# A change to a kernel

A Trainium2 kernel in raw Bass. Each change is traced through the code before it is run; then its result is given, and at the end why.

## The inputs

From the reference program:

~~~python
D_MODEL = 1024
BATCH = 1
SEQ = 512
DEPTH = 1
CHUNK = 64
HEAD_DIM = 64
SB_HEADS = 8
FOX_HEADS = 8
SB_WIDTH = SB_HEADS * HEAD_DIM
FOX_WIDTH = FOX_HEADS * HEAD_DIM
MIX_WIDTH = SB_WIDTH + FOX_WIDTH
FFN_HIDDEN = 2816
Q_BLOCK = 128
N_SUBLAYERS = 3
EPS = 1e-6
IN_COLS = 3 * SB_WIDTH + 4 * FOX_WIDTH + FOX_HEADS
kernel_name = 'hybrid_stickbreak_forgetting_macaron_block'
_drawn_inputs = setup_inputs
def setup_inputs(seed: int = 0) -> dict:
    key = jax.random.key(seed)
    ks = jax.random.split(key, 24)
    f32 = jnp.float32
    def nrm(k, shape, s):
        return jax.random.normal(k, shape, f32) * s
    def gain(k, shape):
        return 1.0 + 0.05 * jax.random.normal(k, shape, f32)
    d = D_MODEL
    return {
        'x': jax.random.normal(ks[0], (BATCH, SEQ, d), f32),
        'c': jax.random.normal(ks[1], (BATCH, d), f32),
        'w_ada': nrm(ks[2], (DEPTH, d, 3 * N_SUBLAYERS * d), 0.5 * d ** -0.5),
        'b_ada': nrm(ks[3], (DEPTH, 3 * N_SUBLAYERS * d), 0.02),
        'g_ffn1': gain(ks[4], (DEPTH, d)),
        'w_ffn1_up': nrm(ks[5], (DEPTH, d, 2 * FFN_HIDDEN), d ** -0.5),
        'w_ffn1_down': nrm(ks[6], (DEPTH, FFN_HIDDEN, d), FFN_HIDDEN ** -0.5),
        'g_mix': gain(ks[7], (DEPTH, d)),
        'w_in': nrm(ks[8], (DEPTH, d, IN_COLS), d ** -0.5),
        'b_forget': 2.0 + 0.5 * jax.random.normal(ks[9], (DEPTH, FOX_HEADS), f32),
        'g_fox_q': gain(ks[10], (DEPTH, HEAD_DIM)),
        'g_fox_k': gain(ks[11], (DEPTH, HEAD_DIM)),
        'g_sb_out': gain(ks[12], (DEPTH, SB_WIDTH)),
        'g_fox_out': gain(ks[13], (DEPTH, FOX_WIDTH)),
        'w_out': nrm(ks[14], (DEPTH, MIX_WIDTH, d), MIX_WIDTH ** -0.5),
        'g_ffn2': gain(ks[15], (DEPTH, d)),
        'w_ffn2_up': nrm(ks[16], (DEPTH, d, 2 * FFN_HIDDEN), d ** -0.5),
        'w_ffn2_down': nrm(ks[17], (DEPTH, FFN_HIDDEN, d), FFN_HIDDEN ** -0.5),
        'g_final': gain(ks[18], (d,)),
    }
def setup_inputs(seed=0):
    import zlib
    import numpy as np
    out = dict(_drawn_inputs(seed))
    spreads = {}
    factors = {'g_ffn1': 7.599,
     'g_mix': 3.992,
     'g_fox_q': 8.0,
     'g_fox_k': 8.0,
     'g_sb_out': 27.889,
     'g_fox_out': 42.478,
     'g_ffn2': 7.903}
    for name, (base, spread) in spreads.items():
        noise = np.random.default_rng([zlib.crc32(name.encode()), seed]).standard_normal(out[name].shape)
        drawn = base * np.exp(spread * noise) if base else spread * noise
        out[name] = __import__('jax').numpy.asarray(drawn.astype(out[name].dtype))
    for name, factor in factors.items():
        out[name] = (out[name] * factor).astype(out[name].dtype)
    return out
~~~

## The kernel

This version passes the check below. Parts that the changes do not touch are left out, as marked.

~~~python
from contextlib import ExitStack
import concourse.bass as bass
from concourse import mybir
ALU = mybir.AluOpType
ACT = mybir.ActivationFunctionType
F32 = mybir.dt.float32
F32R = mybir.dt.float32r
BF16 = mybir.dt.bfloat16
AX_X = mybir.AxisListType.X
EXP_LN_SET = "natural_log_exp_and_others"
P = 128
SEQ = 512
TB = SEQ // P
D = 1024
KC = D // P
FFN = 2816
FC = FFN // P
# ... lines 18 to 20 left out
EPS = 1e-6
# ... lines 22 to 27 left out
P1, P5, P2, P6, P7, P4, P3 = range(7)
# ... lines 29 to 55 left out
HALF = SEQ // 2
# ... lines 57 to 59 left out
DOWN_PIECES = tuple((name, *source, half, add) for name, first, second in (
    (S1, (0, 1), (1, 1)), (S2, (0, 0), (S1, None)), (S3, (0, 0), (0, 1)), (S4, (1, 0), (S2, None)))
    for add, source in enumerate((first, second)) for half in range(2))
# ... lines 63 to 139 left out
        c, part, half = queue[0]
# ... lines 141 to 191 left out
        before = units[p - 1] if p else None
# ... lines 193 to 255 left out
):
    ctx = ExitStack()
    with ctx:
# ... lines 259 to 295 left out
        small = keep("small", [P, 32])
# ... lines 297 to 309 left out
        ada_w = at("ada_w", [P, 2, D], F32, region + 2 * FC * SEQ * 4)
        ada_acc = at("ada_acc", [P, D], F32, region + 2 * FC * SEQ * 4 + 2 * D * 4)
        xr_nat = at("xr_nat", [P, TB, D], F32, region)
        x_nat = at("x_nat", [P, TB, D], F32, region + TB * D * 4)
        xr = at("xr", [P, KC, SEQ], F32, region + TB * D * 4)
        scale_line = at("scale_line", [P, 2, SEQ], F32, region + 2 * FC * SEQ * 4 + 3 * D * 4)
        vecs = at("vecs", [P, P], F32, region + 109056)
        ada_first = at("ada_first", [P, 4, KC, SEQ], F32, region + 2 * TB * D * 4)
        w2_hi = at("w2_hi", [P, SPLIT, WS], F32R, region)
        w2_lo = at("w2_lo", [P, SPLIT, WS], F32R, region + SPLIT * WS * 4)
        KB = 1024
# ... lines 321 to 347 left out
        y = at("y", [P, TB, D], F32, h_offset + 16 * KB)
        gfin_row = at("gfin_row", [P, D], F32, region + 22 * KB + 5632)
# ... lines 350 to 356 left out
        v_hi = keep("v_hi", [P, 2, 2 * TB, 3, HD], F32R)
        v_lo = keep("v_lo", [P, 2, 2 * TB, 3, HD], F32R)
# ... lines 359 to 386 left out
        assert region + 2 * FC * SEQ * 4 + 3 * D * 4 <= beyond + 3 * SEQ * 4
        w_sums = nc.dram_tensor("w_sums", (4 * SEQ, (FC - SEVEN0) * P), F32).ap()
        d_sums = nc.dram_tensor("d_sums", (4, K_HALF * P, SEQ), F32).ap()
        bank = [ctx.enter_context(nc.psum_tensor(f"bank{i}", [P, SEQ], F32)) for i in range(8)]
# ... lines 391 to 401 left out
        x_in = [sem(f"x_in{tb}") for tb in range(TB)]
        w_in_sem = [sem(f"w_loaded{i}") for i in range(RAW)]
        ada_in = [sem("ada_loaded0"), sem("ada_loaded1")]
        gfin_in = sem("gfin_in")
# ... lines 406 to 409 left out
        x_turned = sem("x_turned")
        x_upd, sq_done, sq_added = sem("x_upd"), sem("sq_done"), sem("sq_added")
# ... lines 412 to 414 left out
        silu_done, hid_f32, hid_hi_done, hid_done = (
            sem("silu_done"), sem("hid_f32"), sem("hid_hi_done"), sem("hid_done"))
# ... lines 417 to 440 left out
        t_sum, out_kept = sem("t_sum"), sem("out_kept")
        y_first, ms_half = sem("y_first"), sem("ms_half")
# ... lines 443 to 449 left out
        ssq_done, ms_done, fln_done, frstd_done, y_done, stored = (
            sem("ssq_done"), sem("ms_done"), sem("fln_done"), sem("frstd_done"), sem("y_done"), sem("stored"))
# ... lines 452 to 487 left out
        def k_made(j):
            if j >= SBJ:
                return nrm_hi, norm_of("k", j) + 1
            ci = [c for c, chunk in enumerate(CHUNKS) if chunk[0:2] == ("k", j)][0]
            until = STEPS.index(("evac", ci))
            return chunk_hi, 1 + sum({"v": 2, "q": 1, "k": 1, "g": 0}[CHUNKS[step[1]][0]]
                                     for step in STEPS[:until] if step[0] == "evac")
        def z_read(unit):
            return (d_ready, unit + 1) if unit < 5 * SBJ else (max_done, unit - 5 * SBJ + 1)
        def side(h):
            return slice(h * HALF, (h + 1) * HALF)
        def uses(f, q):
            return T_UP2 + 4 * (f - 1) + (2, 1, 3, 4)[q]
        def parts(f, n):
            return 3 * (f - SEVEN0) + n
        def half_of(buf, n, width=HALF):
            return buf[:, n * width:(n + 1) * width]
        kept_g1, kept_g2 = half_of(tmp_a[:, 0, :], 0), half_of(tmp_a[:, 0, :], 1)
        kept_c12, kept_c21 = half_of(tmp_a[:, 1, :], 0), half_of(tmp_a[:, 1, :], 1)
        def bank_of(f, what):
            return {"first": (0, 1), "sixth": (6, 3), "fifth": (7, 2)}[what][f % 2]
        def sum_of(f, what):
            return half_of(bank[bank_of(f, what)], 0)
        hid11, hid12, hid21, hid22 = (hid[:, k * K_HALF:(k + 1) * K_HALF, n * HALF:(n + 1) * HALF]
                              for k in range(2) for n in range(2))
        moving = {P1: hid11, P5: hid11, P2: hid21, P6: hid11, P7: hid12, P4: hid21, P3: hid22}
        t_made = {P5: 3, P6: 6, P7: 9, P4: 12}
        bank_set = {P1: (4, 5), P2: (4, 5), P5: (0, 7), P3: (0, 7), P6: (6, 1), P7: (6, 1), P4: (6, 1)}
# ... lines 516 to 522 stand in the diff
            return 3 * KC + sum(len(parts) for _, parts, _ in SETS[:s]) + (s > 2)
        def last_added(n):
            return added(len(SETS)) + n
        def chunk_done(i, n):
# ... lines 527 to 533 stand in the diff
                n += step[0] in ("stat", "decay")
                if step == until:
                    return n
        block = ctx.enter_context(nc.Block())
        @block.gpsimd
        def _(pool):
            g = nc.gpsimd
            made = [0]
            def link(ins):
                made[0] += 1
                ins.then_inc(consts, 1)
                pool.wait_ge(consts, made[0])
            def select(buf, compare, fill, base, width):
                link(g.affine_select(out=buf[:], in_=buf[:], compare_op=compare, fill=fill, base=base,
                                     pattern=[[-1, width]], channel_multiplier=1))
            for buf in (ident, ident_bf):
                link(g.memset(buf[:], 0.0))
                select(buf, ALU.not_equal, 1.0, 0, P)
            assert made[0] == N_IDENT
            for buf in (mask_strict, mask_causal, pair_mean, rowsel_f):
                link(g.memset(buf[:], 0.0))
            link(g.memset(ones[:], 1.0))
            select(mask_strict, ALU.is_gt, NEG, 0, P)
            select(mask_causal, ALU.is_ge, NEG, 0, P)
            for h in range(2):
                link(g.memset(pair_mean[h * HD:(h + 1) * HD, h * HD:(h + 1) * HD], 1.0 / HD))
            for base in (0, -32):
                select(rowsel_f, ALU.not_equal, 1.0, base, JOBS)
# ... lines 562 to 571 left out
            gate_a, gate_b = w_rows[0:SEQ, c0:FFN], w_rows[SEQ:D, c0:FFN]
            up_a, up_b = w_rows[0:SEQ, FFN + c0:2 * FFN], w_rows[SEQ:D, FFN + c0:2 * FFN]
# ... lines 574 to 579 left out
            def one_piece(dst, src, add):
# ... lines 581 to 584 left out
                if add:
                    ins = g.dma_start(dst, src, accum_op=ALU.add, max_dma_last_dim=2 * width)
# ... lines 587 to 605 left out
            def down_piece(name, k_half, c_half, half, add):
# ... lines 607 to 614 left out
                if add:
                    ins = g.dma_start(dst, src, accum_op=ALU.add, max_dma_last_dim=2048)
# ... lines 617 to 662 left out
        def _(sp):
            def load_w(t, slot, dst, src):
                sp.wait_ge(w_lo_done, t - RAW + 1)
                sp.dma_start(dst, src).then_inc(w_in_sem[slot], 16)
# ... lines 667 to 670 left out
            def load_up_first(n):
                c0 = n // 2 * P + n % 2 * FFN
                sp.dma_start(tile8(w_raw, n), up_v[0][:, :, c0:c0 + P]).then_inc(w_in_sem[n], 16)
            def load_ada(block, k):
                sp.wait_ge(ada_mul, KC * block + k - 1)
                sp.dma_start(ada_w[:, k % 2, :], ada_v[:, k, bass.ds(block * D, D)]).then_inc(ada_in[k % 2], 16)
            def load_pair(p, n):
                c0 = (p < 2) * D + p % 2 * SEQ
                sp.dma_start(ada_first[:, p, 2 * n:2 * n + 2, :], ada_v[:, 2 * n:2 * n + 2, c0:c0 + SEQ])\
# ... lines 680 to 683 left out
            for tb in range(TB):
                sp.dma_start(x_nat[:, tb, :], x[0, tb * P:(tb + 1) * P, :]).then_inc(x_in[tb], 16)
# ... lines 686 to 695 left out
            sp.dma_start(b_f[:], b_forget.rearrange("o h -> h o")).then_inc(fbias_in, 16)
            sp.dma_start(wf_raw[:], in_v[:, :, 7 * 512:7 * 512 + JOBS]).then_inc(wf_in, 16)
            sp.wait_ge(ada_mul, 2 * KC)
            with sp.Fori(0, UP_BLOCKS) as i:
# ... lines 700 to 704 left out
            with sp.Fori(0, 2) as i:
# ... lines 706 to 721 left out
            with sp.Fori(0, KC // RAW) as i:
# ... lines 723 to 727 left out
            def load_seven(f, q):
                n = f - SEVEN0
                if n == 0:
                    sp.wait_ge(w_used, T_UP2)
                elif n == 1:
                    sp.wait_ge(w_lo_done, T_UP2 + RAW)
                elif n == 2:
                    sp.wait_ge(w_used, T_UP2 + 4)
                else:
                    sp.wait_ge(w_used, uses(f - 3, q))
                if n == 0 and q == 1:
                    sp.wait_ge(sums_made, 16 * (N_PIECES + N_BEFORE))
# ... lines 740 to 745 left out
                sp.dma_start(up_raw[n % 3][q][:].rearrange("p (k n) -> p k n", n=P), src).then_inc(up_in[n % 3][q], 16)
            for f in range(SEVEN0, FC):
                for q in range(4):
                    load_seven(f, q)
            def load_down(t):
                i, n = divmod(t, 4)
                if t < 2:
                    sp.wait_ge(w_used, uses(FC - 3, 3))
                elif t < 4:
                    sp.wait_ge(w_used, uses(FC - 1, (0, 2)[t - 2]))
                elif t < D_RAW:
                    sp.wait_ge(w_used, T_DOWN2)
                    sp.wait_ge(hid_f32, 2 * FC)
                else:
                    sp.wait_ge(w_used, T_DOWN2 + t - D_RAW + 1)
                if i in (P1, P2, P4):
                    k_half, c_half = {P1: (0, 0), P2: (1, 0), P4: (1, 1)}[i]
                    k = k_half * K_HALF
                    src = down_v[1][:, k:k + K_HALF, c_half * SEQ + n * P:c_half * SEQ + (n + 1) * P]
                else:
                    name = {P5: S1, P6: S2, P7: S3, P3: S4}[i]
                    if n == 0:
                        sp.wait_ge(sums_made, 16 * (N_PIECES + {S1: 4, S2: 8, S3: 12, S4: 16}[name]))
                    src = d_sums[name].rearrange("(k p) n -> p k n", p=P)[:, :, n * P:(n + 1) * P]
                sp.dma_start(d_raw[t % D_RAW][:], src).then_inc(down_in[t % D_RAW], 16)
            for t in range(N_DOWN):
                load_down(t)
                if t == D_RAW:
                    sp.wait_ge(w_used, T_DOWN2)
# ... lines 775 to 781 stand in the diff
                sp.wait_ge(y_done, tb + 1)
                sp.dma_start(out[0, tb * P:(tb + 1) * P, 0:512], y[:, tb, 0:512]).then_inc(stored, 16)
            sp.wait_ge(stored, 16 * 6)
        @block.tensor
        def _(pe):
            mm = nc.tensor.matmul
            def three(dst, wh, wl, xh, xl, start, stop, skip=False):
                mm(dst, wh, xh, start=start, stop=False, skip_group_check=skip)
                mm(dst, wh, xl, start=False, stop=False, skip_group_check=skip)
                return mm(dst, wl, xh, start=False, stop=stop, skip_group_check=skip)
            def split_ready(t):
                pe.wait_ge(w_lo_done, t + 1)
            def scale_row(p, k):
                if k % 2 == 0:
                    pe.wait_ge(piece_in[p][k // 2], 16)
                last = mm(bank[4 + p][:], cond[:, k:k + 1].broadcast_to([P, P]), ada_first[:, p, k, :],
                          start=k == 0, stop=k == KC - 1)
                if k == KC - 1:
                    last.then_inc(row_up, 1)
            def scale_rest_row():
                pe.wait_ge(scale_rest, KC - ON_PE[SCALE_A])
                mm(bank[4 + SCALE_A][:], ones[:, 0:1].broadcast_to([P, P]), ada_acc[:, SEQ:2 * SEQ],
                   start=False, stop=True).then_inc(row_up, 1)
            def scale_columns(p):
                pe.wait_ge(row_kept, p + 1)
                for j in range(4):
                    last = mm(bank[7 - 3 * p][:, j:j + 1], scale_line[0:1, p, j * P:(j + 1) * P], ones[0:1, :],
# ... lines 809 to 827 left out
            def turn_x(k):
                if k >= 4:
                    pe.wait_ge(x_upd, k - 3)
                for tb in range(TB):
# ... lines 832 to 835 left out
                    if k == 0 and tb < TB - 1:
                        warm(3)
                last.then_inc(x_turned, 1)
            def turn_xr(k):
                if 3 <= k < KC - 1:
                    pe.wait_ge(x_upd, k + 2)
                elif k == KC - 1:
                    pe.wait_ge(xr_ready, 4)
                for tb in range(TB):
# ... lines 845 to 905 left out
            def up_pair(base, f, j, hid0):
                for half in range(2):
                    split_ready(base + 2 * f + half)
                    if half == 0:
                        pe.wait_ge(hid_f32, hid0 + f - 1)
# ... lines 911 to 928 left out
            for n in range(KC - 1):
                pe.wait_ge(x_upd, n + KC - 1)
# ... lines 931 to 940 left out
            pe.wait_ge(x_upd, n + KC - 1)
# ... lines 942 to 997 left out
            for step in STEPS:
                kind = step[0]
                if kind == "proj":
# ... lines 1001 to 1013 left out
                    if what == "v":
                        part = t - first_tile
                        for kk in range(2 * half, 2 * half + 2):
                            k = 4 * part + kk
                            for tb in range(TB):
# ... lines 1019 to 1084 left out
                elif kind == "values":
# ... lines 1086 to 1094 left out
                    for kb in range(TB):
                        q0 = min(kb, 2)
                        blocks = slice(3 * kb + q0, 3 * kb + TB)
                        vh, vl = (v[:, slot, 2 * kb + pl, h:h + 2, :] for v in (v_hi, v_lo))
                        ph, pl_ = (p[:, h, blocks, :] for p in (pt_hi, pt_lo))
                        last = three(bank[6][:, q0 * P:], vh, vl, ph, pl_, h == 0 and kb == 0,
                                     h == 1 and kb == TB - 1)
# ... lines 1102 to 1121 left out
            for n in range(4, KC - 1):
                pe.wait_ge(x_upd, 2 * KC + (n - 4 if n < 6 else n - 2) + 1)
# ... lines 1124 to 1129 left out
            pe.wait_ge(x_upd, 2 * KC + n - 1)
# ... lines 1131 to 1170 left out
            for f in range(SEVEN0, FC):
# ... lines 1172 to 1183 left out
                elif n == 1:
                    pe.wait_ge(hid_f32, FC + 2)
                else:
                    pe.wait_ge(c21_done, n - 1)
                product(sixth, f, 1, 0, *c_t2, True).then_inc(part_done, 1)
                if n == 0:
                    pe.wait_ge(combo_done, 2)
                elif n >= 2:
                    pe.wait_ge(c12_done, n - 1)
                product(fifth, f, 1, 1, *c_t1, True).then_inc(w_used, 1)
                pe.wait_ge(p1_done, n + 1)
                product(first, f, 0, 1, *b21, False).then_inc(w_used, 1)
                split_ready(t + 2)
                if n == 0:
                    pe.wait_ge(combo_done, 3)
                pe.wait_ge(u_done, n + 1)
                product(sixth, f, 2, 0, *c_t3, False).then_inc(part_done, 1)
                pe.wait_ge(p5_done, n + 1)
                product(fifth, f, 2, 1, *b22, False).then_inc(w_used, 1)
                split_ready(t + 3)
                if n == 0:
                    pe.wait_ge(combo_done, 4)
                pe.wait_ge(c22_part, n + 1)
                product(sixth, f, 3, 0, *c_t4, False).then_inc(w_used, 1)
            def down_chunk(i, n):
                dst = product_bank(i, n)
                opens = i in (P1, P5, P6) and n % 2 == 0 or (i, n) == (P3, 3)
                if i in (P2, P7, P4, P3):
                    pe.wait_ge(out_kept, evacuated({P2: 1, P7: 4, P4: 5, P3: 2}[i], (n | 1) + 1))
# ... lines 1213 to 1219 stand in the diff
                    if n == 0 and k in (0, 4, 8):
                        pe.wait_ge(hid_done, FC + 3 * i + k // 4 + 1)
                    last = three(dst, d_hi[t % D_HI][:, k, :], d_lo[t % D_RAW][:, k, :], x_hi[i % 2][:, k, :],
                                 x_lo[i % 2][:, k, :], opens and k == 0, k == K_HALF - 1, skip=True)
                    if (i, n, k) == (P3, 3, 5):
                        pe.wait_ge(x_upd, last_added(3))
                        for tb in range(2, TB):
                            turn_out(tb, 0, range(2, 3))
                last.then_inc(w_used, 1)
            def turn_out(tb, half, chunks):
                for b in chunks:
                    last = nc.tensor.transpose(turn_place(tb, half)[:, b * P:(b + 1) * P],
                                               xT[:, 4 * half + b, tb * P:(tb + 1) * P], ident[:])
                last.then_inc(x_turned, 1)
            for i in (P1, P5, P2, P6):
                for n in range(4):
                    down_chunk(i, n)
            pe.wait_ge(x_upd, added(4))
            for tb in range(2):
                turn_out(tb, 0, range(4))
            for i in (P7, P4):
# ... lines 1241 to 1252 stand in the diff
            down_chunk(P3, 3)
            pe.wait_ge(x_upd, last_added(4))
            pe.wait_ge(ssq_done, 8)
            for tb in range(2, TB):
                turn_out(tb, 0, range(3, 4))
        @block.scalar
        def _(act):
            a = nc.scalar.activation
            def split_hi(t, slot=None, raw=None, used=None):
                s = t % SPLIT if slot is None else slot
                r = t % RAW if raw is None else raw
                act.wait_ge(w_in_sem[r], landed(t, r))
                if used is not None:
                    act.wait_ge(w_used, used + 1)
                else:
                    act.wait_ge(w_used, t - SPLIT + 1)
                a(w_hi[:, s, :], w_raw[:, r, :], ACT.Copy).then_inc(w_hi_done, 1)
            def down_high(t):
                act.wait_ge(down_in[t % D_RAW], 16 * (t // D_RAW + (2 if t % D_RAW < 4 else 1)))
                if t in (1, 2):
                    act.wait_ge(w_used, uses(FC - 1, 2 * t - 2))
                elif t in (3, 4):
                    act.wait_ge(w_used, T_DOWN2)
                    act.wait_ge(hid_f32, 2 * FC)
                elif t >= D_HI:
                    act.wait_ge(w_used, T_DOWN2 + t - D_HI + 1)
                a(d_hi[t % D_HI][:], d_raw[t % D_RAW][:], ACT.Copy).then_inc(w_hi_done, 1)
            def keep_out(s, n):
# ... lines 1281 to 1283 left out
                if s >= 2:
                    act.wait_ge(x_upd, added(s - 1))
                a(out_part[s % 2][:, n, :], product_bank(i, n), ACT.Copy,
                  scale=(gate if sign > 0 else amp)[:, k0 + n:k0 + n + 1]).then_inc(out_kept, 1)
                if (s, n) == (2, 3):
                    a(last_fifth[:], product_bank(i, n), ACT.Copy, scale=amp[:, n:n + 1]).then_inc(out_kept, 1)
            def moving_high(i, j):
                k0, k1 = K_GROUPS[j]
                if i == P1:
                    act.wait_ge(hid_f32, FC + k1)
# ... lines 1294 to 1301 left out
                a(x_hi[i % 2][:, k0:k1, :], moving[i][:, k0:k1, :], ACT.Copy, scale=-1.0 if i == P3 else 1.0)\
# ... lines 1303 to 1311 left out
            def square_nat(tb):
                act.wait_ge(x_in[tb], 16)
                a((tmp_a if tb % 2 == 0 else tmp_b)[:].rearrange("p b n -> p (b n)"), x_nat[:, tb, :], ACT.Square,
                  accum_out=small[:, 16 + tb:17 + tb]).then_inc(nat_sq, 1)
            def keep_x(k):
                act.wait_ge(x_turned, k + 1)
                a(xT[:, k, :], bank[k % 4][:], ACT.Copy).then_inc(x_upd, 1)
            for tb in range(TB):
# ... lines 1320 to 1322 left out
            act.wait_ge(nat_sq, TB)
            a(small[:, 20:24], small[:, 16:20], ACT.Ln, bias=EPS, scale=1.0 / D).then_inc(nat_ln, 1)
            act.wait_ge(nat_ln, 1)
            a(small[:, 20:24], small[:, 20:24], ACT.Exp, scale=-0.5).then_inc(nat_rstd, 1)
# ... lines 1327 to 1363 left out
            def silu_left(f):
                act.wait_ge(w_used, uses(f, 0))
                act.wait_ge(hid_f32, FC + f)
# ... lines 1367 to 1373 left out
            def keep_xr(k):
                act.wait_ge(xr_turned, k + 1)
                if k == 0:
                    act.wait_ge(x_turned, KC)
# ... lines 1378 to 1409 left out
            def hidden_high(f, j, hid0):
                act.wait_ge(hid_f32, hid0 + f + 1)
# ... lines 1412 to 1433 left out
            for n in range(KC - 1):
                for part in range(3):
                    t = T_DOWN1 + 3 * n + part
                    if part == 2:
                        act.wait_ge(x_upd, n + KC + 1)
# ... lines 1439 to 1448 left out
            def side_square(s, h):
                act.wait_ge(*((x_left, s), (x_upd, (s + 1) * KC))[h])
                act.wait_ge(sq_added, (KC + 1) * (s - 1) + KC)
                a(tmp_a[:, 1, side(h)], xT[:, KC - 1, side(h)], ACT.Square).then_inc((sq_left, sq_done)[h], 1)
            def side_rstd(s, h, b):
                act.wait_ge((sum_left, sum_done)[h], s)
                a(rstd[:, side(h)], bank[b][:, 0:HALF], ACT.Ln, bias=EPS, scale=1.0 / D).then_inc((ln_left, ln_done)[h], 1)
# ... lines 1456 to 1484 left out
            for step in STEPS:
# ... lines 1486 to 1548 left out
                elif kind == "stat":
# ... lines 1550 to 1554 left out
                    a(rstd[:], bank[7][:], ACT.Ln, bias=EPS).then_inc(stat_read, 1)
# ... lines 1556 to 1594 left out
                elif kind == "prep":
# ... lines 1596 to 1600 left out
                    for s, (h, i, c0) in enumerate(UNITS[u]):
                        seg = buf[:, c0:c0 + (i + 1) * P]
                        last = a(seg, seg, ACT.Exp, bias=small[:, 4 * (unit % 2) + s:4 * (unit % 2) + s + 1],
                                 accum_out=small[:, 8 + 4 * (unit % 2) + s:9 + 4 * (unit % 2) + s])
# ... lines 1605 to 1618 left out
            for n in range(KC - 1):
# ... lines 1620 to 1623 left out
                act.wait_ge(x_upd, n + 2 * KC + 1)
# ... lines 1625 to 1683 left out
            nc.scalar.preload_act_table_set(EXP_LN_SET)
            down_high(2)
            act.wait_ge(gacc_done, 4)
            def square_out(tb, half, c0, c1, column):
                src = turn_place(tb, half)[:, c0:c1]
                a(y[:, tb, 512 * half + c0:512 * half + c1], src, ACT.Square, accum_out=small[:, column + tb:column + tb + 1])\
                    .then_inc(ssq_done, 1)
            def out_rstd(tb, column, ready):
                act.wait_ge(ms_done, ready)
                a(small[:, 28 + tb:29 + tb], small[:, column + tb:column + tb + 1], ACT.Ln, bias=small[:, 24 + tb:25 + tb],
                  scale=1.0 / D).then_inc(fln_done, 1)
                act.wait_ge(fln_done, tb + 1)
                a(small[:, 28 + tb:29 + tb], small[:, 28 + tb:29 + tb], ACT.Exp, scale=-0.5).then_inc(frstd_done, 1)
            for i in (P1, P5, P2, P6, P7, P4, P3):
                for n in range(4):
                    if i < P3:
                        for j in HIGH_STEPS[n]:
                            moving_high(i + 1, j)
                    if n % 2 == 0 and (i or n):
                        done = i if n else i - 1
                        for m in range(2):
                            for part, entry in enumerate(SETS):
                                if entry[0] == done:
                                    keep_out(part, 2 - n + m)
                    if 4 * i + n + LEAD < N_DOWN:
                        down_high(4 * i + n + LEAD)
                if i == P7:
# ... lines 1711 to 1727 stand in the diff
                square_out(tb, 0, 0, 384, 8)
            for tb in range(2, TB):
                act.wait_ge(x_turned, KC + tb + 9)
                square_out(tb, 0, 384, 512, 20)
            for tb in range(2, TB):
                act.wait_ge(ssq_done, tb + 7)
# ... lines 1734 to 1740 stand in the diff
        @block.vector
        def _(dve):
            v = nc.vector
            def split_lo(t, slot=None, raw=None):
                s = t % SPLIT if slot is None else slot
                r = t % RAW if raw is None else raw
                dve.wait_ge(w_hi_done, t + 1)
                v.tensor_tensor(w_lo[:, s, :], w_raw[:, r, :], w_hi[:, s, :].bitcast(F32), ALU.subtract)\
                    .then_inc(w_lo_done, 1)
            def down_low(t):
                dve.wait_ge(w_hi_done, T_DOWN2 + t + 1)
                v.tensor_tensor(d_lo[t % D_RAW][:], d_raw[t % D_RAW][:], d_hi[t % D_HI][:].bitcast(F32), ALU.subtract)\
                    .then_inc(w_lo_done, 1)
            def moving_sum(i, j):
                k0, k1 = K_GROUPS[j]
                rows = slice(k0, k1)
                if i == P5:
                    dve.wait_ge(hid_f32, FC + K_HALF)
                    dve.wait_ge(hid_done, FC + 1 + j)
                    ins = v.tensor_tensor(hid11[:, rows, :], hid12[:, rows, :], hid11[:, rows, :], ALU.subtract)
                elif i == P6:
                    dve.wait_ge(hid_f32, 2 * FC)
                    dve.wait_ge(hid_done, FC + 6)
                    ins = v.tensor_tensor(hid11[:, rows, :], hid22[:, rows, :], hid11[:, rows, :], ALU.subtract)
                elif i == P4:
                    dve.wait_ge(hid_done, FC + 9)
                    dve.wait_ge(t_sum, 4 + j)
# ... lines 1768 to 1772 left out
            def moving_low(i, j):
# ... lines 1774 to 1777 left out
                if i == P3:
# ... lines 1779 to 1782 left out
            def add_out(s, m):
                where = SETS[s][1][m]
                k0, h = x_part[where]
                dve.wait_ge(out_kept, evacuated(s, 4))
                dve.wait_ge(x_upd, added(s) + m)
                v.tensor_tensor(xT[:, k0:k0 + 4, side(h)], xT[:, k0:k0 + 4, side(h)], out_part[s % 2], ALU.add)\
                    .then_inc(x_upd, 1)
                if s == 2:
                    dve.wait_ge(out_kept, evacuated(3, 0))
                    v.tensor_tensor(xT[:, 3, side(1)], xT[:, 3, side(1)], last_fifth[:], ALU.add).then_inc(x_upd, 1)
            def last_update(n):
                dve.wait_ge(w_used, chunk_done(P3, n))
                dve.wait_ge(x_upd, last_added(n))
                v.scalar_tensor_tensor(xT[:, n, side(1)], product_bank(P3, n), amp[:, n:n + 1], xT[:, n, side(1)],
                                       ALU.mult, ALU.add).then_inc(x_upd, 1)
            v.memset(vecs[:], 0.0).then_inc(vec_zero, 1)
            v.memset(wf[:].bitcast(F32), 0.0).then_inc(wf_zero, 1)
            def ada_product(k, source, products):
                if k == 0:
                    ins = v.tensor_scalar(ada_acc[:], source, cond[:, 0:1], None, ALU.mult)
                else:
                    dve.wait_ge(ada_mul, products)
                    ins = v.scalar_tensor_tensor(ada_acc[:], source, cond[:, k:k + 1], ada_acc[:], ALU.mult, ALU.add)
                ins.then_inc(ada_mul, 1)
            def piece_product(p, k):
# ... lines 1808 to 1812 left out
                else:
                    dve.wait_ge(ada_mul, KC * (p - 2) + k)
                    ins = v.scalar_tensor_tensor(ada_acc[:, c0:c0 + SEQ], ada_first[:, p, k, :], cond[:, k:k + 1],
                                                 ada_acc[:, c0:c0 + SEQ], ALU.mult, ALU.add)
                ins.then_inc(ada_mul, 1)
            def scale_rest_product(k):
# ... lines 1819 to 1822 left out
                else:
# ... lines 1824 to 1826 left out
                    ins = v.scalar_tensor_tensor(acc, ada_first[:, SCALE_A, k, :], cond[:, k:k + 1], acc, ALU.mult, ALU.add)
                ins.then_inc(scale_rest, 1)
            def piece_sum(order, c0, b):
                dve.wait_ge(ada_col, order)
                v.tensor_tensor(ada[:, c0:c0 + 4], bank[b][:, 0:4], vcol[:, c0:c0 + 4], ALU.add).then_inc(ada_out, 1)
            def first_amp(half):
                dve.wait_ge(ada_out, half + 2)
                v.scalar_tensor_tensor(amp[:, 4 * half:4 * half + 4], ada[:, KC + 4 * half:KC + 4 * half + 4], 1.0,
                                       vcol[:, R_G[0] + 4 * half:R_G[0] + 4 * half + 4], ALU.add, ALU.mult)\
# ... lines 1836 to 1839 left out
            def ada_sum(block, columns):
                dve.wait_ge(ada_col, columns)
                for half in range(2):
                    v.tensor_reduce(small[:, 16 + 4 * half:20 + 4 * half],
                                           bank[4 + half][:].rearrange("p (j n) -> p j n", n=P), AX_X, ALU.add).then_inc(ada_red, 1)
                dve.wait_ge(ada_red, 2 * columns - 8)
                v.tensor_tensor(ada[:, bass.ds(KC * block, KC)], small[:, 16:24], vcol[:, bass.ds(KC * block, KC)], ALU.add)\
                    .then_inc(ada_out, 1)
            def coefficients(s):
                dve.wait_ge(ada_out, 3 * s + 4)
                v.scalar_tensor_tensor(amp[:], ada[:, (3 * s + 1) * KC:(3 * s + 2) * KC], 1.0, col(R_G[s], KC),
                                       ALU.add, ALU.mult).then_inc(coef, 1)
# ... lines 1852 to 1875 left out
            def sixth_plus_first(f):
                dve.wait_ge(part_done, parts(f, 2))
                dve.wait_ge(p1_done, f - SEVEN0 + 1)
                v.tensor_tensor(kept_u, sum_of(f, "sixth"), kept_p1[f % 2], ALU.add).then_inc(u_done, 1)
            def right_up(f):
                n = f - SEVEN0
                dve.wait_ge(part_done, parts(f, 3))
                v.tensor_tensor(kept_c22, sum_of(f, "sixth"), kept_p1[f % 2], ALU.add).then_inc(c22_part, 1)
                dve.wait_ge(c22_part, n + 1)
                dve.wait_ge(p5_done, n + 1)
                v.tensor_tensor(kept_c22, kept_c22, kept_p5[f % 2], ALU.add).then_inc(c22_done, 1)
            def right_gate(f):
# ... lines 1888 to 1890 left out
                if n == 0:
                    dve.wait_ge(hid_f32, FC + 2)
                else:
                    dve.wait_ge(g2_done, n)
                v.tensor_tensor(kept_c12, sum_of(f, "fifth"), kept_u, ALU.add).then_inc(c12_done, 1)
            def left_up(f):
                dve.wait_ge(w_used, uses(f, 3))
                v.tensor_tensor(kept_c21, sum_of(f, "sixth"), kept_p1[f % 2], ALU.add).then_inc(c21_done, 1)
            def both_hidden(f):
# ... lines 1900 to 1902 left out
                v.scalar_tensor_tensor(half_of(hid[:, f, :], 0), kept_c21, -1.0, kept_g1, ALU.mult, ALU.mult)
                dve.wait_ge(c22_done, n + 1)
                dve.wait_ge(g2_done, n + 1)
                v.scalar_tensor_tensor(half_of(hid[:, f, :], 1), kept_c22, -1.0, kept_g2, ALU.mult, ALU.mult)\
                    .then_inc(hid_f32, 1)
# ... lines 1908 to 1912 left out
            def h_full(k):
# ... lines 1914 to 1916 left out
                v.tensor_scalar(tmp[:, k % 4, :], xr[:, k, :], amp[:, k:k + 1], ada[:, k:k + 1], ALU.mult, ALU.add)\
# ... lines 1918 to 1923 left out
            def hidden_first(f):
                dve.wait_ge(silu_done, f + 1)
                dve.wait_ge(w_used, 2 * f + 2)
                v.tensor_tensor(tmp_b[:, f, :], tmp_a[:, f, :], bank[2 + f][:], ALU.mult).then_inc(hid_f32, 1)
# ... lines 1928 to 1932 left out
            v.tensor_scalar(cond[:], cond[:], 1.0, None, ALU.add).then_inc(cond_1, 1)
# ... lines 1934 to 1939 left out
            for tb in range(TB):
                v.tensor_scalar(xr_nat[:, tb, :], x_nat[:, tb, :], small[:, 20 + tb:21 + tb], None, ALU.mult)\
# ... lines 1942 to 1989 left out
            def hidden(base, f, j, hid0, first=False):
# ... lines 1991 to 1994 left out
                v.tensor_tensor(tmp_b[:, j, :], tmp_a[:, j, :], bank[2 + j][:], ALU.mult).then_inc(hid_f32, 1)
# ... lines 1996 to 2004 left out
            def start_squares(s):
                dve.wait_ge(hid_f32, FC)
# ... lines 2007 to 2010 left out
            def add_squares(s, n, j):
# ... lines 2012 to 2014 left out
                v.tensor_tensor(ssum[:], ssum[:], tmp_a[:, (j + 1) % 2, :], ALU.add).then_inc(sq_added, 1)
# ... lines 2016 to 2027 left out
            for n in range(KC - 1):
                i, j = divmod(n, 4)
                for part in range(3):
# ... lines 2031 to 2037 left out
                    if part == 2:
                        dve.wait_ge(w_used, t + 1)
                        v.scalar_tensor_tensor(xT[:, n, :], bank[j % 2][:], gate[:, n:n + 1], xT[:, n, :], ALU.mult, ALU.add)\
                            .then_inc(x_upd, 1)
# ... lines 2042 to 2047 left out
            def low_apart(i, hi, lo):
                dve.wait_ge(w_hi_done, T_MIX + i + 1)
                for c in range(2):
                    last = v.tensor_tensor(lo[c][:], half_of(w_raw[:, (T_MIX + i) % RAW, :], c, WS // 2),
                                           half_of(hi[:], c, WS // 2).bitcast(F32), ALU.subtract)
                last.then_inc(w_lo_done, 1)
            def side_square_added(s, h):
                dve.wait_ge(*((sq_left, s), (sq_done, s * KC))[h])
                dve.wait_ge(sq_added, s * (KC + 1))
                v.tensor_tensor(ssum[:, side(h)], ssum[:, side(h)], tmp_a[:, 1, side(h)], ALU.add).then_inc(sq_folded, 1)
            low_apart(0, w6_hi, w6_lo)
            def side_update(s, h):
                dve.wait_ge(*((left_done, s), (w_used, (T_MIX, T_UP2)[s - 1]))[h])
                n = KC - 1
                v.scalar_tensor_tensor(xT[:, n, side(h)], bank[(1, 3)[h]][:, 0:HALF], gate[:, n:n + 1], xT[:, n, side(h)],
                                       ALU.mult, ALU.add).then_inc((x_left, x_upd)[h], 1)
# ... lines 2064 to 2068 left out
            def side_low(s, h, k):
                dve.wait_ge(*((h_hi_left, KC * (s - 1) + k + 1), (h_hi_done, KC * s + k + 1))[h])
                v.scalar_tensor_tensor(h_lo[:, k, side(h)], h_f32[:, k, side(h)] if s == 2 else tmp[:, k % 4, side(h)],
                                       ada[:, 3 * KC * s + k:3 * KC * s + k + 1], h_hi[:, k, side(h)].bitcast(F32),
                                       ALU.add, ALU.subtract).then_inc((h_left, h_done)[h], 1)
# ... lines 2074 to 2103 left out
            for step in STEPS:
# ... lines 2105 to 2113 left out
                elif kind == "forget":
                    if step[1] == 0:
                        dve.wait_ge(f_logit, 1)
                        dve.wait_ge(fbias_in, 16)
                        v.tensor_scalar(f_z, bank[5][0:JOBS, :], b_f[:], None, ALU.add).then_inc(f_sum, 1)
                        dve.wait_ge(f_sum, 1)
                        v.tensor_tensor(f_z, bank[5][32:32 + JOBS, :], f_z, ALU.add).then_inc(f_sum, 1)
                    elif step[1] == 3:
# ... lines 2122 to 2125 left out
                        v.tensor_tensor_scan(f_e, f_z, f_e, 0.0, ALU.add, ALU.subtract).then_inc(f_dve, 1)
# ... lines 2127 to 2198 left out
                elif kind == "prep":
# ... lines 2200 to 2210 left out
                    else:
# ... lines 2212 to 2217 left out
                        for s, (h, i, c0) in enumerate(UNITS[u]):
                            n = (i + 1) * P
                            last = v.tensor_tensor_reduce(
                                out=buf[:, c0:c0 + n], in0=zb[:, c0:c0 + n], in1=f_keys[:, h, 0:n], scale=1.0,
                                scalar=-3.0e38, op0=ALU.subtract, op1=ALU.max, accum_out=small[:, s0 + s:s0 + s + 1])
# ... lines 2223 to 2225 left out
                        v.tensor_scalar(small[:, s0:s0 + ns], small[:, s0:s0 + ns], -1.0, None, ALU.mult)\
                            .then_inc(zf_ready, 1)
                elif kind == "sum" and step[1] < SBJ:
# ... lines 2229 to 2233 left out
                    for h, i, c0 in UNITS[u]:
                        n = (i + 1) * P
                        back = slice(c0 + n - 1, c0 - 1 if c0 else None, -1)
                        last = v.tensor_tensor_scan(buf[:, back], tmp_a[:, unit % 2, back], buf[:, back],
                                                    0.0, ALU.add, ALU.add)
# ... lines 2239 to 2241 left out
                elif kind == "sum":
# ... lines 2243 to 2247 left out
                    v.reciprocal(small[:, s0:s0 + ns], small[:, s0:s0 + ns]).then_inc(inv_done, 1)
                    dve.wait_ge(inv_done, fx + 1)
                    for s, (h, i, c0) in enumerate(UNITS[u]):
                        seg = buf[:, c0:c0 + (i + 1) * P]
                        last = v.tensor_scalar(seg, seg, small[:, s0 + s:s0 + s + 1], None, ALU.mult)
# ... lines 2253 to 2262 left out
            for n in range(KC - 1):
# ... lines 2264 to 2266 left out
                v.scalar_tensor_tensor(xT[:, n, :], bank[n if n < 4 else n % 2][:], gate[:, n:n + 1], xT[:, n, :],
                                       ALU.mult, ALU.add).then_inc(x_upd, 1)
# ... lines 2269 to 2304 left out
            v.tensor_tensor(c_b, b22, c_a, ALU.add).then_inc(combo_made, 1)
# ... lines 2306 to 2311 left out
            def hidden2_first(f):
                dve.wait_ge(silu_done, FC + f + 1)
                dve.wait_ge(w_used, T_UP2 + 2 * f + 2)
                v.tensor_tensor(hid[:, f, :], tmp_a[:, f, :], bank[2 + f][:], ALU.mult).then_inc(hid_f32, 1)
# ... lines 2316 to 2346 left out
            moving_low(P1, 1)
            down_low(0)
            moving_low(P1, 2)
            right_up(f)
            down_low(1)
            right_gate(f)
            left_up(f)
            both_hidden(f)
            moving_sum(P5, 0)
            down_low(2)
            moving_sum(P5, 1)
            moving_sum(P5, 2)
            def out_scaled(tb, half):
                cols = slice(half * 512, (half + 1) * 512)
                v.scalar_tensor_tensor(y[:, tb, cols], turn_place(tb, half)[:], small[:, 28 + tb:29 + tb],
                                       gfin_row[:, cols], ALU.mult, ALU.mult).then_inc(y_done, 1)
            for i in (P1, P5, P2, P6, P7, P4):
                for n in range(4):
                    for j in LOW_STEPS[n]:
                        moving_low(i + 1, j)
                    if 4 * i + n + LEAD < N_DOWN:
                        down_low(4 * i + n + LEAD)
                    if i in SUM_STEPS:
                        for j in SUM_STEPS[i][1][n]:
                            moving_sum(SUM_STEPS[i][0], j)
                    if i in ADD_STEPS:
                        for part in ADD_STEPS[i][n]:
# ... lines 2374 to 2401 stand in the diff
                dve.wait_ge(ms_half, tb - 1)
                v.scalar_tensor_tensor(small[:, 24 + tb:25 + tb], small[:, 8 + tb:9 + tb], 1.0 / D, small[:, 24 + tb:25 + tb],
                                       ALU.mult, ALU.add).then_inc(ms_done, 1)
            for tb in range(2, TB):
                dve.wait_ge(frstd_done, tb + 1)
                out_scaled(tb, 0)
_INS = ["x", "c", "w_ada", "b_ada", "g_ffn1", "w_ffn1_up", "w_ffn1_down", "g_mix", "w_in", "b_forget", "g_fox_q",
        "g_fox_k", "g_sb_out", "g_fox_out", "w_out", "g_ffn2", "w_ffn2_up", "w_ffn2_down", "g_final"]
_OUTS = [((1, SEQ, D), "float32")]
def kernel(**inputs):
    import numpy as _np
    import concourse.bacc as _bacc
    from concourse import mybir as _mybir
    from concourse.bass_utils import run_bass_kernel_spmd as _run
    nc = _bacc.Bacc("TRN2", target_bir_lowering=False, num_devices=1)
    arrays, args = {}, []
    for name in _INS:
        a = _np.ascontiguousarray(inputs[name])
        arrays[f"in_{name}_dram"] = a
        args.append(nc.dram_tensor(f"in_{name}_dram", a.shape, _mybir.dt.from_np(a.dtype), kind="ExternalInput").ap())
    for i, (shape, dtype) in enumerate(_OUTS):
        dt = _mybir.dt.from_np(_np.dtype(dtype))
        args.append(nc.dram_tensor(f"out_{i}_dram", shape, dt, kind="ExternalOutput").ap())
    hybrid_block_kernel(nc, *args)
    r = _run(nc, [arrays], core_ids=[0])
    return r.results[0]["out_0_dram"]
~~~

## The check

Each version is built for the chip and then run in the instruction-level simulator with its race detector on. The run must end, and the outputs must be finite and agree with the reference within bounds. A version can fail by a data race, a semaphore race, a deadlock, NaN or inf, wrong values, a read of memory that it has not written, or a refusal by the build. The simulator fills memory that was never written with NaN and refuses most reads of bytes that still belong to an earlier tile.

## Change 1, to the kernel above

~~~diff
--- before.py
+++ after.py
@@ -516,7 +516,7 @@
         x_part = {"x11": (0, 0), "x12": (0, 1), "x21": (4, 0), "x22": (4, 1)}
         out_part = [buf[:].rearrange("p a (b n) -> p (a b) n", n=HALF) for buf in (tmp_a, tmp_b)]
         def product_bank(i, n):
-            return half_of(bank[4], 0) if (i, n) == (P3, 3) else half_of(bank[bank_set[i][n // 2]], n % 2)
+            return half_of(bank[0], 0) if (i, n) == (P3, 3) else half_of(bank[bank_set[i][n // 2]], n % 2)
         def evacuated(s, n):
             return 4 * s + n + (s > 2 or s == 2 and n > 3)
         def added(s):
@@ -527,7 +527,7 @@
             last = n if (i, n) in ((P3, 2), (P3, 3)) else n | 1
             return T_DOWN2 + 4 * i + last + 1
         def turn_place(tb, half):
-            return bank[((2, 4), (3, 5), (2, 6), (3, 1))[tb][half]]
+            return bank[((2, 4), (3, 5), (6, 6), (1, 1))[tb][half]]
         def stat_uses(until):
             n = 0
             for step in STEPS:
@@ -775,7 +775,7 @@
                     sp.wait_ge(hid_f32, 2 * FC)
                     sp.dma_start(gfin_row[:], g_final.partition_broadcast(P)).then_inc(gfin_in, 16)
             for tb in range(2):
-                sp.wait_ge(y_first, tb + 1)
+                sp.wait_ge(y_first, tb + 3)
                 sp.wait_ge(y_done, tb + 1)
                 sp.dma_start(out[0, tb * P:(tb + 1) * P, :], y[:, tb, :]).then_inc(stored, 16)
             for tb in range(2, TB):
@@ -1213,7 +1213,7 @@
                 elif i == P5 and n == 0:
                     pe.wait_ge(hid_f32, 2 * FC)
                 if (i, n) == (P3, 3):
-                    pe.wait_ge(y_done, 1)
+                    pe.wait_ge(x_upd, last_added(2))
                 t = 4 * i + n
                 pe.wait_ge(w_lo_done, T_DOWN2 + t + 1)
                 for k in range(K_HALF):
@@ -1241,12 +1241,17 @@
                 for n in range(4):
                     down_chunk(i, n)
             down_chunk(P3, 0)
-            pe.wait_ge(x_upd, last_added(0))
-            for tb in range(TB):
+            pe.wait_ge(out_kept, evacuated(6, 4))
+            pe.wait_ge(x_upd, added(6))
+            for tb in range(2, TB):
                 turn_out(tb, 1, range(4))
             down_chunk(P3, 1)
+            pe.wait_ge(x_upd, last_added(0))
+            for tb in range(2):
+                turn_out(tb, 1, range(4))
             down_chunk(P3, 2)
             pe.wait_ge(y_first, 2)
+            pe.wait_ge(ssq_done, 4)
             pe.wait_ge(x_upd, last_added(2))
             for tb in range(2, TB):
                 turn_out(tb, 0, range(2))
@@ -1711,17 +1716,16 @@
                     for tb in range(2):
                         act.wait_ge(x_turned, KC + tb + 1)
                         square_out(tb, 0, 0, 512, 16)
+            for tb in range(2, TB):
+                act.wait_ge(x_turned, KC + tb + 1)
+                square_out(tb, 1, 0, 512, 16)
             for tb in range(2):
-                act.wait_ge(x_turned, KC + tb + 3)
+                act.wait_ge(x_turned, KC + tb + 5)
                 act.wait_ge(ssq_done, tb + 1)
                 square_out(tb, 1, 0, 512, 20)
             for tb in range(2):
-                act.wait_ge(ssq_done, tb + 3)
+                act.wait_ge(ssq_done, tb + 5)
                 out_rstd(tb, 20, 2)
-            for tb in range(2, TB):
-                act.wait_ge(x_turned, KC + tb + 3)
-                act.wait_ge(ssq_done, tb + 1)
-                square_out(tb, 1, 0, 512, 16)
             for tb in range(2, TB):
                 act.wait_ge(x_turned, KC + tb + 7)
                 act.wait_ge(ssq_done, tb + 3)
@@ -1734,7 +1738,7 @@
                 out_rstd(tb, 20, tb + 1)
             for tb in range(2, TB):
                 act.wait_ge(frstd_done, tb + 1)
-                act.wait_ge(y_first, tb + 1)
+                act.wait_ge(y_first, tb - 1)
                 a(y[:, tb, 512:D], y[:, tb, 512:D], ACT.Copy, scale=small[:, 28 + tb:29 + tb]).then_inc(y_scaled, 1)
                 act.wait_ge(y_scaled, tb - 1)
                 act.dma_start(out[0, tb * P:(tb + 1) * P, 512:D], y[:, tb, 512:D]).then_inc(stored, 16)
@@ -2374,28 +2378,29 @@
                             add_out(part, int(i == P2 and part == 1))
             down_low(N_DOWN - 1)
             add_out(6, 0)
+            dve.wait_ge(hid_f32, 2 * FC)
+            dve.wait_ge(gfin_in, 16)
+            for tb in range(2, TB):
+                dve.wait_ge(ssq_done, tb + 1)
+                v.tensor_tensor(y[:, tb, 512:D], turn_place(tb, 1)[:], gfin_row[:, 512:D], ALU.mult).then_inc(y_first, 1)
+            for n in range(2):
+                last_update(n)
             for tb in range(2):
                 dve.wait_ge(ssq_done, tb + 1)
                 v.tensor_scalar(small[:, 24 + tb:25 + tb], small[:, 16 + tb:17 + tb], 1.0 / D, EPS, ALU.mult, ALU.add)\
                     .then_inc(ms_done, 1)
-            dve.wait_ge(gfin_in, 16)
+            for tb in range(2, TB):
+                dve.wait_ge(ssq_done, tb + 1)
+                v.tensor_scalar(small[:, 24 + tb:25 + tb], small[:, 16 + tb:17 + tb], 1.0 / D, EPS, ALU.mult, ALU.add)\
+                    .then_inc(ms_half, 1)
             for tb in range(2):
                 dve.wait_ge(frstd_done, tb + 1)
-                dve.wait_ge(hid_f32, 2 * FC)
                 cols = slice(0, 512)
                 v.scalar_tensor_tensor(y[:, tb, cols], turn_place(tb, 0)[:], small[:, 28 + tb:29 + tb],
                                        gfin_row[:, cols], ALU.mult, ALU.mult).then_inc(y_first, 1)
                 out_scaled(tb, 1)
-            for n in range(2):
-                last_update(n)
-            for tb in range(2, TB):
-                dve.wait_ge(ssq_done, tb + 3)
-                v.tensor_tensor(y[:, tb, 512:D], turn_place(tb, 1)[:], gfin_row[:, 512:D], ALU.mult).then_inc(y_first, 1)
-            last_update(2)
-            for tb in range(2, TB):
-                dve.wait_ge(ssq_done, tb + 3)
-                v.tensor_scalar(small[:, 24 + tb:25 + tb], small[:, 16 + tb:17 + tb], 1.0 / D, EPS, ALU.mult, ALU.add)\
-                    .then_inc(ms_half, 1)
+                if tb == 0:
+                    last_update(2)
             last_update(3)
             for tb in range(2, TB):
                 dve.wait_ge(ssq_done, tb + 5)
~~~

### Trace

1. The hunks in order.
- `product_bank(P3, 3)` moves from bank 4 to bank 0, half 0.
- `turn_place` becomes tb2 → bank 6 and tb3 → bank 1, for both halves. tb0 (2,4) and tb1 (3,5) stay.
- SP store of tb 0 and 1: `y_first` `tb + 1` → `tb + 3`.
- PE before (P3,3): `y_done` 1 → `x_upd last_added(2)`.
- PE tail: half 1 of tb 2,3 is turned after (P3,0), behind `out_kept evacuated(6, 4)` and `added(6)`. Half 1 of tb 0,1 is turned after (P3,1). `ssq_done` 4 is added before half 0 of tb 2,3.
- ACT: squares of tb 2,3 half 1 come first; wait numbers shift. `y_first` becomes `tb - 1`.
- DVE: tb 2,3 `y_first` products come first, then updates 0 and 1, the mean terms, tb 0, update 2, tb 1, update 3.

2. Semaphore numbering.
- `x_turned` on PE: KC+1,2 (tb 0,1 half 0); KC+3,4 (tb 2,3 half 1); KC+5,6 (tb 0,1 half 1); KC+7,8 (chunks 0-1); KC+9,10 (chunk 2); KC+11,12 (chunk 3).
- `ssq_done` on ACT: 1,2 (tb 0,1 half 0); 3,4 (tb 2,3 half 1); 5,6 (tb 0,1 half 1); 7,8 (columns 0:384); 9,10 (384:512).
- `y_first` on DVE: 1,2 (tb 2,3); 3,4 (tb 0,1). `y_done`: 1,2 for tb 0,1, then 3,4.

3. Waits against that table. ACT asks KC+`tb + 1` = KC+3,4 for tb 2,3 half 1, and KC+`tb + 5` = KC+5,6 for tb 0,1. The kept KC+`tb + 7` is KC+9,10, after chunk 2. `out_rstd` for tb 0,1 asks ssq 5,6, the half-1 squares. SP asks `y_first` 3,4, half 0 of tb 0,1, plus `y_done` 1,2. ACT asks `y_first` 1,2 for tb 2,3. Each semaphore comes from one engine in order, so the counts match their producers.

4. Bank 0 for (P3,3). (P3,0) and (P3,1) occupy its halves, and (P3,3) opens with a start. Can that overwrite something unread? `last_update(n)` waits `last_added(n)` and adds one to `x_upd`, so `last_added(2)` means updates 0 and 1 finished reading bank 0. The start clears bits for the whole bank, as the Trainium skill's PSUM page says of the zero region, but both earlier results have been consumed. (P3,2) lies in bank 7. P5's chunk 3 is supplied by `last_fifth[:]`, as before. Bank 4 no longer serves both purposes, so dropping `y_done` 1 leaves nothing exposed.

5. Banks 6 and 1 for tb 2,3 half 1. P4's sums lie there: n 0,1 in bank 6 and n 2,3 in bank 1. ACT's `keep_out(6, ...)` reads them; PE waits `evacuated(6, 4)` = 24 + 4 + 1 = 29, the last of those reads. No later product uses these banks, since P3 uses 0 and 7.

6. Is xT rows 4-7, tokens 256-511, final at `added(6)`? `add_out(6, 0)` may still be running. `SETS` itself is left out. P4 uses weight quarter `P4: (1, 1)` and `hid21` as its summed moving operand, while P3 uses S4 with `hid22` and updates rows 0-3 of side 1, which is x12. The P1..P7 structure is the seven-product scheme, in which P3 feeds only x12 and P4 only x21. By that structure set 6 writes `"x21": (4, 0)`, side 0, tokens 0-255. The early transposes read side 1, so bytes are disjoint. x22 needs P7's accumulated sum, set 5, complete at `added(6)`. The code agrees: tb 0,1, which hold x21, wait `last_added(0)`. This rests on the inferred `SETS`.

7. Reuse of banks 6 and 1 for half 0. Two readers hold half 1: ACT's square and DVE's `tensor_tensor`. DVE waits `ssq_done` `tb + 1` = 3,4, so the engines never share a bank, and `y[:, tb, 512:D]` is overwritten only after the square wrote it. PE waits `y_first` 2 and `ssq_done` 4 before chunks 0-1, and `last_added(2)` for the updated rows. Chunk 2 goes in at k = 5 after `last_added(3)`; ACT's read of columns 0:384 waits for KC+9,10. Chunk 3 waits `last_added(4)` and `ssq_done` 8, after those reads. No overlap remains.

8. Columns of `small`. Squares write 16,17; 18,19; 20,21; 10,11; 22,23. DVE forms 24-27 from 16-19 after ssq 1-4. ACT's first `out_rstd` pair needs `ms_done` 2. For tb 2,3, `ms_half` 1,2 then `ms_done` 3,4 match `out_rstd(tb, 20, tb + 1)`. Nothing is read before its write.

9. tb 0,1 on DVE. `frstd_done` `tb + 1` follows ACT's wait on ssq 5+tb, so `out_scaled(tb, 1)` overwrites y after the half-1 square and reads bank 4 or 5 after ACT. The half-0 product is covered by the explicit ssq 1,2 waits. `gfin_in` and `hid_f32, 2 * FC` moved ahead of the first DVE write to y, so they still cover every one. ACT's new first square waits only on `x_turned`; its PE source had already waited `hid_f32, 2 * FC` at (P5,0). The allocation of the buffers beneath y is left out, but y's earlier squares also begin at this point after (P3,0).

10. Does the tail hang?
- PE finishes (P3,0); ACT delivers `out_kept` 29 from its loop; DVE has passed `added(6)`. PE turns tb 2,3 half 1 and goes on to (P3,1).
- ACT squares to ssq 4; DVE produces `y_first` 2. Update 0 needs `chunk_done(P3, 0)`, the end of (P3,1), which asks nothing of update 0.
- PE needs `last_added(0)` from `add_out(6, 0)`, then turns tb 0,1 and runs (P3,2).
- ACT gets KC+5,6, then `ms_done` 2, which DVE reaches after update 1. `frstd_done` 1 releases tb 0, and update 2 needs (P3,2) only.
- PE waits `y_first` 2, ssq 4 and `last_added(2)`, all reached; (P3,3) pauses at k = 5 for update 2, which DVE reaches without needing (P3,3). Update 3 then follows, then chunk 3 after ssq 8.
No cycle closes; the final `stored` count is 16 * 6 as before (two whole rows and four halves).

11. Legality. The `tensor_tensor` takes one PSUM input and one SBUF row, within the Trainium skill's limit of one PSUM tensor input for VectorE. No shape or dtype changes.

12. Weighing. The riskiest new access is the early transpose of tb 2,3 half 1: its bank is closed by `pe.wait_ge(out_kept, evacuated(6, 4))`, and its data by `added(6)` with set 6 confined to side 0. Reuse of banks 6 and 1 is closed by `y_first` 2 with `ssq_done` 4. No fault is found; the remaining doubt is the unprinted `SETS` and buffer layout. The forecast is a pass.

Verdict before the run: it passes the check (chance of passing: 88 in 100).

### Result

The version passed the check. It also gave the right result on a Trainium2 chip.

## Why change 1 passed

A near version failed with a data race:

~~~text
PsumBankConflict: PSUM bank conflict (core 0): PE WRITE(bank6) and the earlier Activation READ(bank6) both use PSUM bank 6, partitions 0-31, and nothing orders them: the earlier instruction is Activation instruction #808 and engine PE is only synchronized with Activation instructions through #806.
Prior Instruction I-9391 : ACT Activation wait:S[x_upd]>=31 out=[dt.float32@tmp_a_69_set+256:[[1024, 128], [1, 256]]] in=[dt.float32@bank6_set+256:[[512, 128], [1, 256]], 0, dt.float32@gate_64_set+5:[[8, 128], [1, 1]], 0] func=ActivationFunctionType.Copy  update:S[out_kept]++1
[cut]
~~~

From that version to this one:

~~~diff
--- before.py
+++ after.py
@@ -1242,4 +1242,5 @@
                     down_chunk(i, n)
             down_chunk(P3, 0)
+            pe.wait_ge(out_kept, evacuated(6, 4))
             pe.wait_ge(x_upd, added(6))
             for tb in range(2, TB):
~~~

The riskiest place is the new early `turn_out(tb, 1, range(4))` for tb 2 and 3. It writes banks 6 and 1, where P4's product still waits for ACT's `keep_out(6, n)`. The added `pe.wait_ge(out_kept, evacuated(6, 4))` asks for 24 + 4 + 1 = 29, the last of those reads.

`added(6)` alone does not cover them. It proves that `add_out` has finished sets before 6, each behind `evacuated(s, 4)` of its own set, and says nothing of set 6's copies. The near version lacked only the `out_kept` line. Its message shows ACT reading `bank6_set+256` into `tmp_a`, with `gate` column 5 and `x_upd` at 31: likely `keep_out(6, 1)`, whose wait is `added(s - 1)`. PE knew ACT only through #806, and the read is #808. The PE write is likely a tb 2 transpose.

In the kernel before the change, `last_added(0)` preceded all half-1 transposes; it comes after `add_out(6, 0)`, which waits `evacuated(6, 4)`. Moving to `added(6)` dropped that cover.

The rule is the message's: accesses to one bank and partitions by two engines must be ordered. The Trainium skill's PSUM page says such an overlap raises a hardware error. Later reuse of both banks is closed by `y_first` 2 with `ssq_done` 4.

The trace in hindsight. Step 5 decided it: it names ACT's `keep_out(6, ...)` as the pending reader and recounts 29. Step 9 is false at "y's earlier squares also begin at this point after (P3,0)": the half-0 squares of tb 0 and 1 stand under `if i == P7:` in ACT's loop, before P3. The other counts hold when recomputed. Step 6 rested on the unprinted `SETS`, and step 9 on the unprinted buffer layout. The pass settles that neither caused a failure here.

To carry over. When a transpose into PSUM is moved earlier and its wait is weakened from the sum of a set to the sum of the sets before it, check separately that the set's copies out of the reused banks have finished.
